# A change to a kernel

A Trainium2 kernel in raw Bass. Each change is traced through the code before it is run; then its result is given, and at the end why.

## The inputs

From the reference program:

~~~python
D_MODEL = 1024
BATCH = 1
SEQ = 1024
DEPTH = 2
GRID_W = 64
CTX_LEN = 256
HEAD_DIM = 64
EPS = 1e-6
NEG_INF = -1e30
A_HEADS = 8
A_KV_HEADS = 2
A_GROUP = A_HEADS // A_KV_HEADS
A_WINDOW = 128
A_BLOCK = 128
A_WIDTH = A_HEADS * HEAD_DIM
A_KV_WIDTH = A_KV_HEADS * HEAD_DIM
ROPE_BASE = 10000.0
B_GROUPS = 4
B_WIDTH = B_GROUPS * HEAD_DIM
CONV_W = 3
R_HEADS = 4
R_WIDTH = R_HEADS * HEAD_DIM
R_CHUNK = 128
F_GROUPS = 4
F_WIDTH = F_GROUPS * HEAD_DIM
N_BRANCH = 4
IN_NAMES = ("a_q", "a_k", "a_v", "a_z", "b_u", "b_b", "b_c", "b_z", "r_q", "r_k", "r_v", "r_z", "f_u", "f_z", "merge")
IN_SIZES = (A_WIDTH, A_KV_WIDTH, A_KV_WIDTH, A_WIDTH, B_WIDTH, B_WIDTH, B_WIDTH, B_WIDTH,
            R_WIDTH, R_WIDTH, R_WIDTH, R_WIDTH, F_WIDTH, F_WIDTH, N_BRANCH * D_MODEL)
IN_WIDTH = sum(IN_SIZES)
CTX_KV_NAMES = ("a_k", "a_v", "r_k", "r_v")
kernel_name = "hybrid_gated_branch_diffusion_trunk"
_drawn_inputs = setup_inputs
def setup_inputs(seed: int = 0) -> dict:
    key = jax.random.key(seed)
    ks = jax.random.split(key, 18)
    f32 = jnp.float32
    def nrm(k, shape, scale):
        return jax.random.normal(k, shape, f32) * scale
    decay_base = jnp.log(2.0 ** (5.0 + jnp.arange(R_HEADS, dtype=f32)) - 1.0)
    return {
        "x": nrm(ks[0], (BATCH, SEQ, D_MODEL), 1.0),
        "c": nrm(ks[1], (BATCH, D_MODEL), 1.0),
        "ctx": nrm(ks[2], (BATCH, CTX_LEN, D_MODEL), 1.0),
        "c_ctx": nrm(ks[3], (D_MODEL,), 1.0),
        "w_ada": nrm(ks[4], (DEPTH, D_MODEL, 3 * D_MODEL), 0.5 * D_MODEL ** -0.5),
        "b_ada": nrm(ks[5], (DEPTH, 3 * D_MODEL), 0.02),
        "norm_pre": 1.0 + nrm(ks[6], (DEPTH, D_MODEL), 0.05),
        "norm_post": 1.0 + nrm(ks[7], (DEPTH, D_MODEL), 0.05),
        "w_in": nrm(ks[8], (DEPTH, D_MODEL, IN_WIDTH), D_MODEL ** -0.5),
        "attn_sink": nrm(ks[9], (DEPTH, A_HEADS), 0.5),
        "conv_w": nrm(ks[10], (DEPTH, CONV_W, B_WIDTH), CONV_W ** -0.5),
        "conv_b": nrm(ks[11], (DEPTH, B_WIDTH), 0.02),
        "ret_decay": decay_base + nrm(ks[12], (DEPTH, 2, R_HEADS), 0.1),
        "w_o_attn": nrm(ks[13], (DEPTH, A_WIDTH, D_MODEL), A_WIDTH ** -0.5),
        "w_o_conv": nrm(ks[14], (DEPTH, B_WIDTH, D_MODEL), B_WIDTH ** -0.5),
        "w_o_ret": nrm(ks[15], (DEPTH, R_WIDTH, D_MODEL), R_WIDTH ** -0.5),
        "w_o_fourier": nrm(ks[16], (DEPTH, F_WIDTH, D_MODEL), F_WIDTH ** -0.5),
        "w_out": nrm(ks[17], (DEPTH, D_MODEL, D_MODEL), D_MODEL ** -0.5),
    }
def setup_inputs(seed=0):
    import zlib
    import numpy as np
    out = dict(_drawn_inputs(seed))
    spreads = {}
    factors = {'norm_post': 2.73, 'attn_sink': 8.0, 'conv_b': 8.0}
    for name, (base, spread) in spreads.items():
        noise = np.random.default_rng([zlib.crc32(name.encode()), seed]).standard_normal(out[name].shape)
        drawn = base * np.exp(spread * noise) if base else spread * noise
        out[name] = __import__('jax').numpy.asarray(drawn.astype(out[name].dtype))
    for name, factor in factors.items():
        out[name] = (out[name] * factor).astype(out[name].dtype)
    return out
~~~

## The kernel

This version passes the check below. Parts that the changes do not touch are left out, as marked.

~~~python
from contextlib import ExitStack
import concourse.bass as bass
from concourse import mybir
import numpy as np
F32 = mybir.dt.float32
F32R = mybir.dt.float32r
BF16 = mybir.dt.bfloat16
ALU = mybir.AluOpType
ACT = mybir.ActivationFunctionType
AX = mybir.AxisListType
P = 128
D = 1024
KT = D // P
SEQ = 1024
CTX = 256
DEPTH = 2
GRID_W = 64
HD = 64
# ... lines 19 to 21 left out
RH = 4
# ... lines 23 to 26 left out
LOOK = 3
ADA_COLS = 3 * D // UNIT
STAGED = 4
SBUF_START = 16512
A_Q, A_K, A_V, A_Z, B_U, B_B, B_C, B_Z, R_Q, R_K, R_V, R_Z, F_U, F_Z, MERGE = (
    0, 4, 5, 6, 10, 12, 14, 16, 18, 20, 22, 24, 26, 28, 30)
Z_A, Z_B, Z_R, Z_F, ZT = 0, 4, 6, 8, 10
FILL = (R_Z, R_Z + 1, F_Z, F_Z + 1)
# ... lines 35 to 37 left out
        self.layer, self.ctx, self.full = layer, ctx, full
# ... lines 39 to 42 left out
        self.NT = self.T // P
# ... lines 44 to 47 left out
        self.opens = ctx and layer == 0
        self.done = 0 if ctx else 1
class Count:
    def __init__(self, eng):
        self.eng, self.n, self.i, self.per = eng, {}, None, {}
    def now(self, name, more=0):
        v = self.n.get(name, 0) + more
        if self.i is not None and self.per.get(name):
            return self.i * self.per[name] + v
        return v
    def take(self, name, by=1):
        self.n[name] = self.n.get(name, 0) + by
        return self.now(name)
    def up(self, name, by=1):
        self.n[name] = self.n.get(name, 0) + by
        return by
    def skip(self, name, by):
        self.n[name] = self.n.get(name, 0) + by
    def loop(self, times, body, **per):
        before = dict(self.n)
# ... lines 68 to 75 left out
def tables():
# ... lines 77 to 108 left out
    small = np.concatenate([np.ones((P, 2), np.float32), (P - 1 - i).astype(np.float32), i.astype(np.float32)], 1)
    out["small"] = small
    return out
def trunk(nc, a, out):
    with ExitStack() as ctx:
        def at(name, shape, offset, dt=F32):
            words = int(np.prod(shape[1:])) * (1 if dt != BF16 else 0.5)
            assert SBUF_START + 4 * (offset + words) <= 229368, name
            return nc.alloc_sbuf_tensor_at(name, shape, dt, offset=SBUF_START + 4 * offset)
        hT = [at("hT_hi", [P, KT, SEQ], 0, F32R), at("hT_lo", [P, KT, SEQ], 8192, F32R)]
        Z = 16384
# ... lines 120 to 124 left out
        W = RAW + 6144
# ... lines 126 to 134 left out
        ident = const("ident", [P, P])
# ... lines 136 to 140 left out
        small = const("small", [P, 4])
        cT = const("cT", [P, 2, KT])
        sT = const("silu_cT", [P, 2, KT])
# ... lines 144 to 147 left out
        lg = const("log_gamma", [P, 2 * RH])
# ... lines 149 to 153 left out
        stat = const("token_stats", [P, 3, 8])
        n_stat = const("norm_stats", [P, 3, 8])
        soft = const("softmax_stats", [P, 4, 4])
# ... lines 157 to 167 stand in the diff
        n_sum = at("ada_sum", [P, 2, 3 * KT], Z + 4192)
        n_bias = at("ada_biasT", [P, 3 * KT], Z + 4240)
        n_post = at("norm_postT", [P, KT], Z + 4264)
        n_gate = at("ada_gateT", [P, 2, KT], Z + 4272)
        n_gate_row = at("ada_gate_row", [P, P], Z + 4288)
        x_keep = at("x_tile_kept", [P, 4, D], Z)
        c_late = at("c_tile_late", [P, 2, D], W + 8192)
        n_sq_late = at("norm_square_late", [P, 4, 256], Z + 8192)
        x_first = at("x_tile_first", [P, 4, D], Z + 4096)
        x_tile = at("x_tile", [P, 4, D], W + 10240)
        m_mask = at("mask_f32", [P, 2, P], W + 10240)
        n_sq = at("norm_square", [P, 4, 512], W + 14336)
        n_tmp = at("norm_tmp", [P, 4, 512], Z + 8192)
        q_first = at("a_q_split", [P, 4, SEQ], W, F32R)
        q_next = at("a_q_split_next", [P, 2, SEQ], W + 15368, F32R)
        q_last = [at(f"a_q_split_last{n}", [P, 512], place, F32R) for n, place in enumerate(
            (Z + 3584, Z + 4096, Z + 4608, Z + 9728))]
        rope_a = at("rope_a", [P, 2, SEQ], W + 13312)
        kx = at("a_kT", [P, 2, 2, SEQ], W + 4096, F32R)
# ... lines 187 to 237 left out
        sq_junk = at("square_junk", [P, 512], Z + 3072)
        sq_junk_late = at("square_junk_late", [P, 512], Z + 4608)
        tmp_blk = [at(f"merge_tmp{b}", [P, 4, 512], Z + b * ZT * 512) for b in range(2)]
        gp_blk = [at(f"gate_row{b}", [P, D], Z + b * ZT * 512 + 2048) for b in range(2)]
        assert Const.top - 0 <= 53210, Const.top
        ps = ctx.enter_context(nc.psum_tensor("ps", [P, 8, 512], F32))
        x_mid = nc.dram_tensor("x_mid", (SEQ, D), F32, kind="Internal").ap()
        c_mid = nc.dram_tensor("c_mid", (CTX, D), F32, kind="Internal").ap()
        gate_rows = nc.dram_tensor("gate_rows", (DEPTH, 2, D), F32, kind="Internal").ap()
        names = (
# ... lines 248 to 254 stand in the diff
            "score", "sink_col", "max", "prob", "one_over", "over_wide", "over_turned", "over_saved", "weighed", "pv",
            "pT_turned0", "pT_turned1", "pT_turned2", "pT_high0", "pT_high1", "pT_high2", "pT_low0", "pT_low1", "pT_low2",
            "a_split_high", "a_split", "v_high", "q_sum", "q_high", "out_low", "out_sum", "gated",
            "ret_exp", "scanned", "ret_qx", "k_turned", "kz", "inc", "inc_saved", "sT", "sc", "ret_y", "ret_y_saved",
# ... lines 259 to 264 left out
        sem = {n: ctx.enter_context(nc.semaphore(n)) for n in names}
        landed = [ctx.enter_context(nc.semaphore(f"w_landed{r}")) for r in range(HEAD_RING)]
        x_in = [ctx.enter_context(nc.semaphore(f"x_in{t}")) for t in range(SEQ // P)]
        ada_in = [ctx.enter_context(nc.semaphore(f"w_ada_in{k}")) for k in range(KT)]
# ... lines 269 to 281 left out
        for layer in range(DEPTH):
# ... lines 283 to 346 left out
        def token_tile(p, t):
            if p.late:
                return c_late[:, t, :]
            if p.kept:
                return x_keep[:, t, :] if t < p.TB else x_post[:, 2 * (t - p.TB):2 * (t - p.TB) + 2, :].rearrange("p h n -> p (h n)")
            if p.ctx or t < p.TB:
                return x_tile[:, t, :] if p.ctx else x_first[:, t, :]
            return x_spare[t - p.TB][:, :, 256:512]
# ... lines 355 to 375 left out
        def _(eng):
# ... lines 377 to 379 left out
            def free_from(u):
# ... lines 381 to 383 left out
                elif u < HEAD_RING and u >= RING:
                    eng.wait_ge(sem["mod_cols"], 1)
                elif u >= HEAD_RING:
                    eng.wait_ge(sem["w_split"], lows + RING - HEAD_RING)
            def load(source, shape=None):
                src = source() if callable(source) else source
# ... lines 390 to 397 left out
                if r < RING:
                    eng.dma_start(dst, src).then_inc(landed[r], tally.up(f"w_landed{r}", 16))
                    return
                for half in range(2):
                    if shape == k4:
                        part, place = src[:, 2 * half:2 * half + 2, :], dst[:, half, :].rearrange("p (k n) -> p k n", n=P)
                    else:
                        part, place = src[:, half, :] if shape else src[:, half * 256:(half + 1) * 256], dst[:, half, :]
                    eng.dma_start(place, part).then_inc(landed[r], tally.up(f"w_landed{r}", 16))
# ... lines 407 to 413 left out
            def cols(w, k0, col, kk=4):
                at_ = slice(col, col + P) if isinstance(col, int) else bass.ds(eng.snap(col), P)
                return w[k0 * P:(k0 + kk) * P, at_].rearrange("(k p) n -> p k n", p=P)
            def tiles(l, first, count):
                w = a["w_in"][l]
                def body(i):
                    for t in range(2):
# ... lines 421 to 433 stand in the diff
                        load(a["dft_c"][:, n * P:(n + 1) * P, :].rearrange("c p n -> p c n"), {"c": 2, "n": 256})
                    return
                for odd in range(2):
# ... lines 437 to 439 left out
            def merge(p, b):
                l = p.layer
# ... lines 442 to 451 left out
                def stage(n):
                    col, k = n // KT, n % KT
                    eng.wait_ge(sem["ada_free"], n + 1)
                    eng.dma_start(n_stage[n % STAGED][:, :], a["w_ada"][l + 1][k * P:(k + 1) * P, col * UNIT:(col + 1) * UNIT]).then_inc(
# ... lines 456 to 464 left out
            for p in passes:
                l = p.layer
                if not p.full:
# ... lines 468 to 476 stand in the diff
                fourier(p)
                for b in range(p.NB):
                    merge(p, b)
        @block.gpsimd
        def _(eng):
# ... lines 482 to 510 left out
            def attention(p):
                pairs, turned_before = p.NT * 4, tally.now("over_turned")
# ... lines 513 to 555 left out
            first = 0
# ... lines 557 to 568 left out
        def _(eng):
# ... lines 570 to 574 left out
            def mm(dst, lhsT, rhs, start, stop):
                return eng.matmul(dst, lhsT, rhs, start=start, stop=stop)
# ... lines 577 to 580 left out
            def three(dst, a_hi, a_lo, b_hi, b_lo, start, stop):
                mm(dst, a_hi, b_hi, start, False)
                mm(dst, a_hi, b_lo, False, False)
                return mm(dst, a_lo, b_hi, False, stop)
            def modulation(l):
# ... lines 586 to 599 stand in the diff
                eng.wait_ge(sem["hT_pre"], tally.take("hT_pre"))
                for t in range(p.TB):
                    last = eng.transpose(ps[:, bank, t * P:(t + 1) * P],
                                         token_cols(p, b * p.TB + t, k), ident[:, :])
                last.then_inc(sem["turned"], tally.up("turned"))
# ... lines 605 to 610 stand in the diff
                    eng.wait_ge(sem[name], tally.now(name))
                slots = []
                for n in range(4):
# ... lines 614 to 617 left out
                    for k in range(4):
                        w = slice(k * P, (k + 1) * P)
# ... lines 620 to 685 left out
            def turn_values(p, t, before):
# ... lines 687 to 689 left out
                src = buf[raw_no[p.n, t] % 2]
# ... lines 691 to 694 left out
            def attention(p):
# ... lines 696 to 722 left out
                pairs, probs = len(steps) // 2, tally.now("prob")
                def turn_over(g):
# ... lines 725 to 729 left out
                    eng.transpose(ps[:, 6, 2 * P:3 * P], over_cols[p.s][:, g % 2, :], ident[:, :]).then_inc(
# ... lines 731 to 744 left out
                def values(g, c):
# ... lines 746 to 756 left out
                    for j in range(2 * c, 2 * c + chunk(p, qb, c)):
                        v = vx[:, lo + j, kv, :, :] if j < hi - lo else vc[:, j - (hi - lo), kv, :, :]
                        mm(dst, v, pT_hi[:, j, heads_of(g), :], j == 0, False)
                        last = mm(dst, v, pT_lo[:, j, heads_of(g), :], False, j == count - 1)
# ... lines 761 to 763 left out
                for g in range(pairs + 3):
                    if g < pairs:
                        scores(2 * g)
# ... lines 767 to 774 stand in the diff
                        turn_over(g - 2)
                    if 0 < g <= pairs:
                        turn(g - 1, 2)
                        turn(g - 1, 0)
                        turn(g - 1, 1)
            def late_keys(after, p):
                eng.wait_ge(sem["raw_free"], 2 + raw_no[after.n, A_V] + 1)
                for i, n in enumerate(outside_in(p)):
                    for j in range(2):
                        last = eng.transpose(ps[:, 4 + i, j * P:(j + 1) * P], rk_late[:, j, n * P:(n + 1) * P], ident[:, :])
# ... lines 785 to 793 left out
            def ret_scores(p, i):
# ... lines 795 to 799 left out
                last.then_inc(sem["sT"], tally.up("sT"))
# ... lines 801 to 872 left out
            def latent_fourier(p):
                for j in range(2):
                    eng.wait_ge(sem["folded"], tally.take("folded"))
                    for x in range(p.heads):
                        side, rows = x // 2, slice(x % 2 * P, (x % 2 + 1) * P)
                        for c in range(2):
                            cols = slice(j * 256 + c * P, j * 256 + (c + 1) * P)
# ... lines 880 to 967 left out
                            eng.wait_ge(sem["hT_pre"], tally.now("hT_pre", 4))
# ... lines 969 to 993 left out
            for p in passes:
# ... lines 995 to 1006 left out
                if p.ctx:
                    norm(p)
                    pe_goes_on(eng, tally)
                    eng.wait_ge(sem["hT_pre"], tally.now("hT_pre", 4))
# ... lines 1011 to 1021 left out
                    project(p, 4)
                stage_end(eng, tally, "pe")
# ... lines 1024 to 1029 stand in the diff
                fill = filler(p)
                fill_in(fill, 2 * p.NB)
                turn_values(p, R_V, A_V)
# ... lines 1033 to 1047 left out
        def _(eng):
# ... lines 1049 to 1058 left out
            def act(dst, src, func=ACT.Copy, **kw):
                return eng.activation(dst, src, func, **kw)
            def split_high(count):
                for _ in range(count):
                    if split[0] >= total_units:
                        return
                    u, r = split[0], split[0] % RING
                    split[0] += 1
                    eng.wait_ge(landed[raw_slot(u)], tally.take(f"w_landed{raw_slot(u)}", 16 if raw_slot(u) < RING else 32))
# ... lines 1068 to 1080 stand in the diff
                eng.dma_start(sink[:, :], a["attn_sink"][l:l + 1, :].partition_broadcast(P).rearrange("p a n -> p (a n)")).then_inc(sem["small_in"], tally.up("small_in", 16))
                eng.dma_start(decay[:, :], a["ret_decay"][l:l + 1].rearrange("a d h -> a (d h)").partition_broadcast(P)
                     .rearrange("p a n -> p (a n)")).then_inc(sem["small_in"], tally.up("small_in", 16))
            def log_gamma(step):
                if step == 0:
                    eng.wait_ge(sem["log_one"], tally.take("log_one"))
                    act(lt[:, 1, :], lt[:, 0, :], ACT.Exp, scale=-1.0).then_inc(sem["log_exp"], tally.up("log_exp"))
                elif step == 1:
                    eng.wait_ge(sem["log_one"], tally.take("log_one"))
                    act(lt[:, 3, :], lt[:, 2, :], ACT.Ln).then_inc(sem["log_ln"], tally.up("log_ln"))
                else:
                    eng.wait_ge(sem["log_gamma"], tally.take("log_gamma"))
                    for d in range(2):
                        act(zeta[:, d, :], lg[:, d * RH:(d + 1) * RH], ACT.Exp, scale=small[:, 2 + d:3 + d]).then_inc(sem["act_own"], tally.up("act_own"))
# ... lines 1095 to 1111 stand in the diff
                eng.dma_start(dst, src if len(dst.shape) == 2 else src.rearrange("p (a n) -> p a n", n=256)).then_inc(
                    x_in[t], tally.up(f"x_in{t}", 16))
            def tokens(p, b):
                for t in range(b * p.TB, (b + 1) * p.TB):
                    load_tokens(p, t)
            def square(p, t):
                eng.wait_ge(x_in[t], tally.now(f"x_in{t}"))
# ... lines 1119 to 1128 left out
            def squares(p, b):
                for t in range(b * p.TB, (b + 1) * p.TB):
                    square(p, t)
                root(p, b)
            def high(p, b, k):
                eng.wait_ge(sem["hT_pre"], tally.take("hT_pre"))
# ... lines 1135 to 1139 left out
            def evacuate(p, t, dst, func=ACT.Copy, **kw):
# ... lines 1141 to 1150 left out
                first = 6 + tile_no[p.n, t] % 2 if p.late else fill_bank(p, t) if t in FILL else 2 * (tile_no[p.n, t] % 2)
                act(dst, banks(first, p), func, **kw).then_inc(sem["proj_out"], tally.up("proj_out"))
            def queries_high(p, t):
                src = buf[raw_no[p.n, A_Q + t] % 2]
# ... lines 1155 to 1163 left out
                            last.then_inc(sem["act_own"], tally.up("act_own"))
# ... lines 1165 to 1184 left out
                eng.activation(kc[:, :, 0, :], kd_c[:, :, :], ACT.Copy).then_inc(sem["act_own"], tally.up("act_own"))
# ... lines 1186 to 1191 left out
            def attention(p):
# ... lines 1193 to 1227 left out
                pairs = len(steps) // 2
# ... lines 1229 to 1246 left out
                    act(xi[:, h, :], r_tab[:, 4, :], ACT.Exp, scale=lgd[:, h:h + 1]).then_inc(sem["act_own"], tally.up("act_own"))
                for h in range(RH):
                    act(r_e[:, h, 0, :], r_tab[:, 0, :], ACT.Exp, scale=lg[:, h:h + 1]).then_inc(sem["act_own"], tally.up("act_own"))
# ... lines 1250 to 1264 left out
                def squares(i):
                    eng.wait_ge(sem["ret_mean"], tally.take("ret_mean"))
                    for h in range(RH):
                        if tally.now("ret_square"):
                            eng.wait_ge(sem["ret_square"], tally.now("ret_square"))
                        act(r_sq[:, :], r_y[:, order[i], h, :], ACT.Square,
                            accum_out=r_stat[:, 3, order[i] * RH + h:order[i] * RH + h + 1]).then_inc(
                                sem["ret_square"], tally.up("ret_square"))
# ... lines 1273 to 1278 left out
                            sem["act_own"], tally.up("act_own"))
# ... lines 1280 to 1312 left out
                eng.wait_ge(sem["gate_out"], tally.now("gate_out"))
# ... lines 1314 to 1408 left out
                        sem["gate_out"], tally.up("gate_out", 16))
# ... lines 1410 to 1424 left out
                    act(stat[:, 2, 0:p.TB], stat[:, 1, 4:4 + p.TB], ACT.Sqrt).then_inc(sem["act_own"], tally.up("act_own"))
                    eng.wait_ge(sem["act_own"], tally.now("act_own"))
# ... lines 1427 to 1456 left out
            for p in passes:
# ... lines 1458 to 1484 left out
                sink_column(p, 0)
                if p.kept:
                    states(passes[p.n - 1])
# ... lines 1488 to 1493 stand in the diff
                decay_tables()
                tile_range(p, B_B, R_Q)
# ... lines 1496 to 1517 left out
        def _(eng):
            tally = Count(eng)
            eng.sem_inc(sem["hT_pre"], tally.up("hT_pre", 4))
# ... lines 1521 to 1528 left out
            def tt(dst, x, y, op=ALU.mult):
                return eng.tensor_tensor(dst, x, y, op)
            def constants():
                eng.wait_ge(sem["const_in"], tally.take("const_in", 48))
                eng.tensor_copy(ident_r[:, :], ident[:, :]).then_inc(sem["dve_own"], tally.up("dve_own"))
                eng.tensor_copy(mask_r[:, :, :], m_mask[:, :, :]).then_inc(sem["dve_own"], tally.up("dve_own"))
                eng.wait_ge(sem["dve_own"], tally.now("dve_own"))
            def log_gamma(step):
                if step:
                    log_gamma_next(step)
                    return
                eng.tensor_scalar(lt[:, 1, :], decay[:, :], -1.0, None, ALU.mult).then_inc(sem["dve_own"], tally.up("dve_own"))
                eng.wait_ge(sem["dve_own"], tally.now("dve_own"))
                tt(lt[:, 0, :], decay[:, :], lt[:, 1, :], ALU.max).then_inc(sem["log_one"], tally.up("log_one"))
            def log_gamma_next(step):
                if step == 3:
                    eng.wait_ge(sem["zeta_exp"], tally.take("zeta_exp"))
                    eng.tensor_scalar(zeta[:, :, :], zeta[:, :, :], SCALE, None, ALU.mult).then_inc(sem["dve_own"], tally.up("dve_own"))
# ... lines 1547 to 1550 left out
                eng.wait_ge(sem["log_exp"], tally.take("log_exp"))
                eng.tensor_scalar(lt[:, 2, :], lt[:, 1, :], 1.0, None, ALU.add).then_inc(sem["log_one"], tally.up("log_one"))
                eng.wait_ge(sem["log_one"], tally.now("log_one"))
                eng.tensor_scalar(lt[:, 4, :], lt[:, 2, :], -1.0, None, ALU.add).then_inc(sem["dve_own"], tally.up("dve_own"))
                eng.wait_ge(sem["dve_own"], tally.now("dve_own"))
                tt(lt[:, 4, :], lt[:, 1, :], lt[:, 4, :], ALU.subtract).then_inc(sem["dve_own"], tally.up("dve_own"))
                eng.wait_ge(sem["dve_own"], tally.now("dve_own"))
                eng.reciprocal(lt[:, 5, :], lt[:, 2, :]).then_inc(sem["dve_own"], tally.up("dve_own"))
                eng.wait_ge(sem["dve_own"], tally.now("dve_own"))
                tt(lt[:, 4, :], lt[:, 4, :], lt[:, 5, :]).then_inc(sem["dve_own"], tally.up("dve_own"))
                eng.wait_ge(sem["dve_own"], tally.now("dve_own"))
            def log_gamma_last():
                eng.wait_ge(sem["log_ln"], tally.take("log_ln"))
                tt(lt[:, 4, :], lt[:, 4, :], lt[:, 3, :], ALU.add).then_inc(sem["dve_own"], tally.up("dve_own"))
                eng.wait_ge(sem["dve_own"], tally.now("dve_own"))
                eng.tensor_scalar(lt[:, 5, :], decay[:, :], 0.0, None, ALU.min).then_inc(sem["dve_own"], tally.up("dve_own"))
                eng.wait_ge(sem["dve_own"], tally.now("dve_own"))
                tt(lg[:, :], lt[:, 5, :], lt[:, 4, :], ALU.subtract).then_inc(sem["dve_own"], tally.up("dve_own"))
                eng.wait_ge(sem["dve_own"], tally.now("dve_own"))
                eng.tensor_copy(lgd[0:HD, :], lg[0:HD, 0:RH]).then_inc(sem["dve_own"], tally.up("dve_own"))
                eng.wait_ge(sem["dve_own"], tally.now("dve_own"))
                eng.tensor_copy(lgd[HD:P, :], lg[HD:P, RH:2 * RH]).then_inc(sem["log_gamma"], tally.up("log_gamma"))
            def next_modulation():
                cols = n_cols[:, :, :, :].rearrange("p n c r -> p (n c) r")
                for s in range(2):
                    tt(n_sum[:, s, :], cols[:, :, s], n_bias[:, :], ALU.add).then_inc(sem["dve_own"], tally.up("dve_own"))
                eng.wait_ge(sem["dve_own"], tally.now("dve_own"))
                for s in range(2):
                    ins = tt(n_gate[:, s, :], n_sum[:, s, 2 * KT:3 * KT], n_post[:, :])
                    ins.then_inc(sem["gate_cols"], tally.up("gate_cols")) if s else ins.then_inc(sem["dve_own"], tally.up("dve_own"))
                for s in range(2):
                    eng.tensor_copy(mod[:, s, 1, :], n_sum[:, s, 0:KT]).then_inc(sem["dve_own"], tally.up("dve_own"))
                    eng.scalar_tensor_tensor(mod[:, s, 0, :], n_sum[:, s, KT:2 * KT], 1.0, gpre[:, :],
# ... lines 1584 to 1606 stand in the diff
                eng.tensor_scalar(n_stat[:, 1, at_], n_stat[:, 0, at_], 1.0 / D, EPS, ALU.mult, ALU.add).then_inc(sem["mean"], tally.up("mean"))
            def one_over_root(p, b):
                at_ = slice(b * p.TB, (b + 1) * p.TB)
                eng.wait_ge(sem["root"], tally.take("root"))
                eng.reciprocal(n_stat[:, 0, at_], n_stat[:, 2, at_]).then_inc(sem["dve_own"], tally.up("dve_own"))
                eng.wait_ge(sem["dve_own"], tally.now("dve_own"))
            def scale_tile(p, t):
                eng.tensor_scalar(token_tile(p, t), token_tile(p, t), n_stat[:, 0, t:t + 1], None, ALU.mult).then_inc(sem["normed"], tally.up("normed"))
            def scaled(p, b):
                mean(p, b)
                one_over_root(p, b)
                if p.kept:
                    eng.wait_ge(sem["x_out"], 16 * (passes[0].NT + p.NT))
                for t in range(b * p.TB, (b + 1) * p.TB):
                    scale_tile(p, t)
            def shift(p, b, k, bank):
# ... lines 1623 to 1625 left out
                eng.tensor_scalar(n_tmp[:, k % 4, 0:p.BW], ps[:, bank, 0:p.BW], mod[:, p.s, 0, k:k + 1],
                                  mod[:, p.s, 1, k:k + 1], ALU.mult, ALU.add).then_inc(sem["hT_pre"], tally.up("hT_pre"))
            def low_part(p, b, k):
                c = slice(p.h0 + b * p.BW, p.h0 + (b + 1) * p.BW)
                eng.wait_ge(sem["hT_high"], tally.take("hT_high"))
                ins = tt(hT[1][:, k, c], n_tmp[:, k % 4, 0:p.BW], hT[0][:, k, c].bitcast(F32), ALU.subtract)
                name = "hT_low_odd" if k % 2 else "hT_low"
                ins.then_inc(sem[name], tally.up(name))
# ... lines 1634 to 1646 left out
                                               mod[:, p.s, 1, k:k + 1], ALU.mult, ALU.add).then_inc(sem["hT_pre"], tally.up("hT_pre"))
# ... lines 1648 to 1654 left out
            def to(p, t, outs, last=True):
                src = buf[raw_no[p.n, t] % 2]
# ... lines 1657 to 1659 left out
                    eng.stream_shuffle(turned[:, 0:p.T], src[:, 0:p.T], [(i + 16) % 32 for i in range(32)]).then_inc(sem["dve_own"], tally.up("dve_own"))
                    eng.wait_ge(sem["dve_own"], tally.now("dve_own"))
                    table = rope_a if t <= A_K else rope
                    tt(src[:, 0:p.T], src[:, 0:p.T], table[:, 0, :]).then_inc(sem["dve_own"], tally.up("dve_own"))
                    tt(turned[:, 0:p.T], turned[:, 0:p.T], table[:, 1, :]).then_inc(sem["dve_own"], tally.up("dve_own"))
                    eng.wait_ge(sem["dve_own"], tally.now("dve_own"))
                for n, (dst, row, rows) in enumerate(outs):
                    x = src[row:row + rows, 0:p.T]
                    ins = eng.tensor_copy(dst, x) if p.ctx else tt(dst, x, turned[row:row + rows, 0:p.T], ALU.add)
                    ins.then_inc(sem["raw_free"], tally.up("raw_free")) if last and n == len(outs) - 1 else ins.then_inc(sem["dve_own"], tally.up("dve_own"))
            def split_queries(p, t):
                src = buf[raw_no[p.n, A_Q + t] % 2]
# ... lines 1672 to 1675 left out
                for hh in range(2):
                    rows, other = slice(hh * HD, hh * HD + HD), slice(HD - hh * HD, P - hh * HD)
                    for dst, n0, n in queries(2 * t + hh, p.T):
                        ins = tt(dst[other, :], src[rows, n0:n0 + n], dst[rows, :].bitcast(F32), ALU.subtract)
# ... lines 1680 to 1684 left out
                    eng.tensor_copy(dst[:, 0:4, :], ps[:, 4, :].rearrange("p (n d) -> p n d", d=P)).then_inc(sem["dve_own"], tally.up("dve_own"))
# ... lines 1686 to 1690 left out
            def a_keys(p):
# ... lines 1692 to 1697 left out
                eng.wait_ge(sem["dve_own"], tally.now("dve_own"))
                for which in range(2):
                    outs = halves(kx[:, 0, which, :], kx[:, 1, which, :])
                    for n, (dst, row, rows) in enumerate(outs):
                        src = key[row:row + rows, :]
                        if which == 0:
                            ins = eng.tensor_copy(dst, src)
                        else:
                            high = kx[row:row + rows, row // HD, 0, :]
                            ins = tt(dst, src, high.bitcast(F32), ALU.subtract)
                        name = "raw_free" if which and n == len(outs) - 1 else "dve_own"
                        ins.then_inc(sem[name], tally.up(name))
                    eng.wait_ge(sem["dve_own"], tally.now("dve_own"))
# ... lines 1711 to 1735 left out
                    sem["dve_own"], tally.up("dve_own"))
                tt(vc[:, :, :, 1, :], v_c[:, :, :].rearrange("p t (k d) -> p t k d", k=2),
                   vc[:, :, :, 0, :].bitcast(F32), ALU.subtract).then_inc(sem["a_split"], tally.up("a_split"))
            def attention(p):
# ... lines 1740 to 1764 left out
                def add_halves(g):
# ... lines 1766 to 1768 left out
                    for half in range(2):
                        rows = slice(half * HD, half * HD + HD)
                        ins = tt(o_sum[rows, g % 2, :, :], ps[0:HD, 7, :].rearrange("p (h n) -> p h n", h=4)[:, half::2, :],
                                 o_low[:, half::2, :], ALU.add)
                        ins.then_inc(sem["out_sum"], tally.up("out_sum")) if half else ins.then_inc(
                            sem["dve_own"], tally.up("dve_own"))
                if p.ctx:
                    context_low()
                pairs, groups = len(steps) // 2, len(steps) // 4
                for g in range(pairs + 3):
                    if 1 < g <= pairs + 1:
                        low(g - 2, 2)
                    if g < pairs:
                        maximum(2 * g)
                    if 1 < g <= pairs + 1:
                        low(g - 2, 0)
                    if 0 < g <= pairs:
                        one_over(g - 1)
                    if 1 < g <= pairs + 1:
                        low(g - 2, 1)
                    if g < pairs:
# ... lines 1790 to 1795 stand in the diff
                eng.wait_ge(sem["gated"], tally.now("gated"))
            def convolution(p):
                for j in range(2):
                    src = buf[raw_no[p.n, B_C + j] % 2]
                    placed(p, B_C + j)
                    eng.memset(c_cu[:, j, 1:2], 0.0).then_inc(sem["dve_own"], tally.up("dve_own"))
                    eng.memset(c_cu[:, j, 2 + p.T:3 + p.T], 0.0).then_inc(sem["dve_own"], tally.up("dve_own"))
                    tt(c_cu[:, j, 2:2 + p.T], src[:, 0:p.T], c_u[:, j, 0:p.T]).then_inc(sem["raw_free"], tally.up("raw_free"))
                    eng.wait_ge(sem["raw_free"], tally.now("raw_free"))
                    eng.wait_ge(sem["dve_own"], tally.now("dve_own"))
                    y, u = c_y[:, j, 0:p.T], c_cu[:, j, :]
                    eng.tensor_scalar(y, u[:, 1:1 + p.T], convw[:, j, 0:1], convw[:, j, 3:4], ALU.mult, ALU.add).then_inc(sem["dve_own"], tally.up("dve_own"))
                    eng.wait_ge(sem["dve_own"], tally.now("dve_own"))
                    eng.scalar_tensor_tensor(y, u[:, 2:2 + p.T], convw[:, j, 1:2], y, ALU.mult, ALU.add).then_inc(sem["dve_own"], tally.up("dve_own"))
                    eng.wait_ge(sem["dve_own"], tally.now("dve_own"))
                    eng.scalar_tensor_tensor(y, u[:, 3:3 + p.T], convw[:, j, 2:3], y, ALU.mult, ALU.add).then_inc(sem["dve_own"], tally.up("dve_own"))
                    eng.wait_ge(sem["dve_own"], tally.now("dve_own"))
                    tt(y, y, c_b[:, j, 0:p.T]).then_inc(sem["dve_own"], tally.up("dve_own"))
                    eng.wait_ge(sem["dve_own"], tally.now("dve_own"))
# ... lines 1815 to 1818 left out
            def decay_tables():
# ... lines 1820 to 1824 left out
                tt(dt_[:, :, :], r_e[:, :, 0, :], r_e[:, :, 1, :], ALU.add).then_inc(sem["dve_own"], tally.up("dve_own"))
            def decayed(p, i):
                eng.wait_ge(sem["sT"], tally.take("sT"))
                if i > 1:
                    eng.wait_ge(sem["ret_y"], tally.take("ret_y"))
                for h in range(2):
                    ins = tt(r_sc[:, i % 2, h::2, :],
                             ps[:, h, 0:2 * P].rearrange("p (j n) -> p j n", j=2), dt_[:, h::2, :])
                    ins.then_inc(sem["sc"], tally.up("sc")) if h else ins.then_inc(sem["dve_own"], tally.up("dve_own"))
# ... lines 1834 to 1842 left out
            def states(p):
# ... lines 1844 to 1852 left out
                for i in range(p.NT):
                    eng.wait_ge(sem["k_turned"], tally.take("k_turned"))
                    k = ps[:, i % 2 + (4 if p.late else 0), 0:RH * HD].rearrange("p (h d) -> p h d", h=RH)
                    for d in range(2):
                        ins = tt(r_kz[:, i % 2, :, d, :], k, zeta[:, d, :].unsqueeze(2).to_broadcast([P, RH, HD]))
# ... lines 1858 to 1872 left out
            def retention(p):
# ... lines 1874 to 1905 left out
                def fold(j):
                    if not p.ctx:
                        placed(p, F_U + j)
                        first, second = f_u[:, j, 0:512], f_u[:, j, 512:1024]
                        tt(f_fold[:, j, 0, :], first, second, ALU.add).then_inc(sem["dve_own"], tally.up("dve_own"))
                        tt(f_fold[:, j, 1, :], first, second, ALU.subtract).then_inc(sem["dve_own"], tally.up("dve_own"))
                        for side in range(2):
# ... lines 1913 to 1919 left out
                            for c in range(2):
                                ins = tt(f_sides[:, j, side, c, 1:256], ahead, back, ALU.subtract if c != side else ALU.add)
# ... lines 1922 to 2169 left out
~~~

## The check

Each version is built for the chip and then run in the instruction-level simulator with its race detector on. The run must end, and the outputs must be finite and agree with the reference within bounds. A version can fail by a data race, a semaphore race, a deadlock, NaN or inf, wrong values, a read of memory that it has not written, or a refusal by the build. The simulator fills memory that was never written with NaN and refuses most reads of bytes that still belong to an earlier tile.

## Change 1, to the kernel above

~~~diff
--- before.py
+++ after.py
@@ -157,11 +157,15 @@
         rope = at("rope", [P, 2, SEQ], W + 14336)
         buf = [at("proj_raw0", [P, SEQ], W + 10240), at("proj_raw1", [P, SEQ], W + 11264)]
         turned = at("rope_turned", [P, SEQ], W + 12288)
-        w_ada = at("w_ada", [P, KT, 3 * D], 0)
-        m_rows = at("mod_rows", [P, 3 * D], W)
-        m_bias = at("mod_bias", [P, 3 * D], W + 3072)
-        m_gpost = at("mod_gpost", [P, D], W + 6144)
-        m_gate = at("mod_gate", [P, D], W + 7168)
+        w_ada = [at(f"w_ada{k}", [P, 2 * D], place) for k, place in enumerate(
+            (*(Z + 2048 * k for k in range(5)), W + 6144, W + 8192, W + 16384))]
+        w_gate = [at(f"w_ada_gate{n}", [P, KT, SEQ], 8192 * n)[:, :, 0:512] for n in range(2)]
+        m_rows = at("mod_rows", [P, 3, 512], W)
+        m_bias = at("mod_bias", [P, 2 * D], W + 3072)
+        m_part = at("mod_part", [P, 2, 512], W + 5120)
+        g_bias = at("gate_bias", [P, KT, SEQ], 0)[:, 0:4, 512:768]
+        g_post = at("gate_post", [P, KT, SEQ], 0)[:, 4:8, 512:768]
+        m_gate = at("mod_gate", [P, KT, SEQ], 8192)[:, 0:4, 512:768]
         n_stage = [at(f"ada_w{n}", [P, UNIT], Z + 1536 + 512 * n) for n in range(STAGED)]
         n_part = [at(f"ada_part{s}", [P, 4, P], place) for s, place in enumerate((Z + 3584, Z + 4448))]
         n_cols = at("ada_cols", [P, ADA_COLS, 4, 2], Z + 4096)
@@ -248,7 +252,7 @@
             "act_own", "dve_own",
             "w_high", "w_split", "w_slot", "w_used",
             "const_in", "c_in", "small_in", "gate_out", "x_out", "rope_in", "ret_in", "head_in", "post_in",
-            "silu_c", "mod_rows", "mod_saved", "mod_cols", "gate_made", "log_exp", "log_one", "log_ln",
+            "silu_c", "mod_rows", "mod_saved", "mod_cols", "scale_sum", "scale_copied", "gate_rows", "gate_made", "gate_in", "w_gate_in", "log_exp", "log_one", "log_ln",
             "log_gamma", "zeta_exp",
             "square", "mean", "root", "normed", "turned", "hT_pre", "hT_high", "hT_low", "hT_low_odd",
             "proj_out", "raw_free", "v_turned",
@@ -421,13 +425,24 @@
                         for u in range(2):
                             load(cols(w, 4 * u, i * (2 * P) + (first + t) * P), k4)
                 rounds(count // 2, body, 4)
-            def ada(layer, k):
-                if k > 1:
-                    eng.wait_ge(ada_in[k - 2], 16)
-                eng.dma_start(w_ada[:, k, :], a["w_ada"][layer][k * P:(k + 1) * P, :]).then_inc(ada_in[k], 16)
+            def constants():
+                eng.dma_start(cT[:, :, :], a["c_cols"]).then_inc(sem["c_in"], tally.up("c_in", 16))
+                eng.dma_start(ident[:, :], a["ident"]).then_inc(sem["const_in"], tally.up("const_in", 16))
+                eng.dma_start(small[:, :], a["small"]).then_inc(sem["const_in"], tally.up("const_in", 16))
+                eng.dma_start(m_mask[:, :, :], a["mask"]).then_inc(sem["const_in"], tally.up("const_in", 16))
             def modulation(p):
                 for k in range(KT):
-                    ada(p.layer, k)
+                    if k > 1:
+                        eng.wait_ge(ada_in[k - 2], 16)
+                    eng.dma_start(w_ada[k][:, :], a["w_ada"][p.layer][k * P:(k + 1) * P, 0:2 * D]).then_inc(ada_in[k], 16)
+                    if k == 2:
+                        for t in range(p.NT):
+                            eng.dma_start(token_tile(p, t), a["ctx"][0][t * P:(t + 1) * P, :]).then_inc(x_in[t], 16)
+            def gate_slices(p):
+                for k in range(KT):
+                    for n in range(2):
+                        eng.dma_start(w_gate[n][:, k, :], a["w_ada"][p.layer][k * P:(k + 1) * P, 2 * D + n * 512:2 * D + (n + 1) * 512]).then_inc(
+                            sem["w_gate_in"], tally.up("w_gate_in", 16))
             def fourier(p):
                 if p.ctx:
                     for n in range(2):
@@ -468,9 +483,12 @@
                     tiles(l, A_K, 2)
                     tiles(l, R_K, 4)
                     continue
+                if p.ctx:
+                    constants()
+                    modulation(p)
                 tiles(l, A_Q, 2)
                 if p.ctx:
-                    modulation(p)
+                    gate_slices(p)
                 tiles(l, A_Q + 2, F_U - 2)
                 tiles(l, F_Z, 2)
                 tiles(l, F_U, 2)
@@ -586,14 +604,27 @@
                 eng.wait_ge(sem["silu_c"], tally.take("silu_c"))
                 for k in range(KT):
                     eng.wait_ge(ada_in[k], 16)
-                    for n in range(6):
-                        ins = mm(ps[0:2, n, :], sT[:, :, k], w_ada[:, k, n * 512:(n + 1) * 512], k == 0, k == KT - 1)
+                    for n in range(3):
+                        ins = mm(ps[0:2, n, :], sT[:, :, k], w_ada[k][:, n * 512:(n + 1) * 512], k == 0, k == KT - 1)
                         if k == KT - 1:
                             ins.then_inc(sem["mod_rows"], tally.up("mod_rows"))
-                eng.wait_ge(sem["mod_saved"], tally.take("mod_saved", 6))
-                for c in range(2 * KT):
-                    last = eng.transpose(ps[:, 6, 2 * c:2 * c + 2], m_rows[0:2, c * P:(c + 1) * P], ident[0:2, 0:2])
+                eng.wait_ge(sem["scale_copied"], tally.take("scale_copied"))
+                for c in range(4):
+                    for s in range(2):
+                        col, w = 2 * (12 + c) + s, slice(c * P, (c + 1) * P)
+                        mm(ps[:, 3, col:col + 1], m_part[:, s, w], small[:, 0:1], True, False)
+                        mm(ps[:, 3, col:col + 1], m_bias[0:1, 3 * 512 + c * P:3 * 512 + (c + 1) * P], small[0:1, 0:1], False, True)
+                eng.wait_ge(sem["mod_saved"], tally.take("mod_saved", 3))
+                for c in range(12):
+                    last = eng.transpose(ps[:, 3, 2 * c:2 * c + 2], m_rows[0:2, c // 4, c % 4 * P:(c % 4 + 1) * P], ident[0:2, 0:2])
                 last.then_inc(sem["mod_cols"], tally.up("mod_cols"))
+            def gate_products(i):
+                if i == 0:
+                    eng.wait_ge(sem["w_gate_in"], tally.take("w_gate_in", 16 * 2 * KT))
+                k, n = i // 2, i % 2
+                last = mm(ps[0:2, 2 * n, :], sT[:, :, k], w_gate[n][:, k, :], k == 0, k == KT - 1)
+                if k == KT - 1:
+                    last.then_inc(sem["gate_rows"], tally.up("gate_rows"))
             def turn_tokens(p, b, k, bank):
                 if k == 0:
                     eng.wait_ge(sem["normed"], tally.take("normed", p.TB))
@@ -605,6 +636,8 @@
             def norm(p):
                 for b in range(p.done, p.NB):
                     for k in range(KT):
+                        if p.opens and k == 3:
+                            eng.wait_ge(sem["hT_pre"], tally.now("hT_pre", 2))
                         turn_tokens(p, b, k, k % 4)
             def first_tiles(p):
                 for name in () if p.kept else ("hT_low", "hT_low_odd"):
@@ -767,8 +800,12 @@
                     if g > 2:
                         values(g - 3, 0)
                         values(g - 3, 1)
+                    if p.opens and g < KT:
+                        gate_products(2 * g)
                     if g < pairs:
                         scores(2 * g + 1)
+                    if p.opens and g < KT:
+                        gate_products(2 * g + 1)
                     if g > 2:
                         values(g - 3, 2)
                     if 1 < g <= pairs + 1:
@@ -1024,6 +1061,8 @@
                 attention(p)
                 pe_goes_on(eng, tally)
                 eng.wait_ge(sem["prob"], tally.take("prob", 2))
+                if p.opens:
+                    eng.wait_ge(sem["gate_made"], tally.take("gate_made"))
                 project(p, 8)
                 pe_goes_on(eng, tally)
                 project(p, 6)
@@ -1068,13 +1107,10 @@
                     eng.wait_ge(sem["w_used"], tally.take("w_used"))
                     act(split_like(w_hi[:, r, :], u), raw_unit(u)).then_inc(sem["w_high"], tally.up("w_high"))
             def constants():
-                eng.dma_start(cT[:, :, :], a["c_cols"]).then_inc(sem["c_in"], tally.up("c_in", 16))
-                eng.dma_start(ident[:, :], a["ident"]).then_inc(sem["const_in"], tally.up("const_in", 16))
-                eng.dma_start(m_mask[:, :, :], a["mask"]).then_inc(sem["const_in"], tally.up("const_in", 16))
-                eng.dma_start(small[:, :], a["small"]).then_inc(sem["const_in"], tally.up("const_in", 16))
-                eng.wait_ge(sem["c_in"], tally.now("c_in"))
+                small_tables(0)
+                eng.dma_start(m_bias[0:2, :], a["b_ada"][0:1, 0:2 * D].partition_broadcast(2).rearrange("p a n -> p (a n)")).then_inc(sem["small_in"], tally.up("small_in", 16))
+                eng.wait_ge(sem["c_in"], tally.take("c_in", 16))
                 act(sT[:, :, :], cT[:, :, :], ACT.Silu).then_inc(sem["silu_c"], tally.up("silu_c"))
-                split_high(LOOK)
             def small_tables(l):
                 eng.dma_start(gpre[:, :], a["norm_pre_cols"][l]).then_inc(sem["small_in"], tally.up("small_in", 16))
                 eng.dma_start(convw[:, :, :], a["conv_cols"][l]).then_inc(sem["small_in"], tally.up("small_in", 16))
@@ -1095,17 +1131,24 @@
                     act(gch[:, :], lgd[:, :], ACT.Exp, scale=float(P)).then_inc(sem["zeta_exp"], tally.up("zeta_exp"))
             def modulation(p):
                 l = p.layer
-                small_tables(l)
-                eng.dma_start(m_bias[0:2, :], a["b_ada"][l:l + 1, :].partition_broadcast(2).rearrange("p a n -> p (a n)")).then_inc(sem["small_in"], tally.up("small_in", 16))
-                eng.dma_start(m_gpost[0:2, :], a["norm_post"][l:l + 1, :].partition_broadcast(2).rearrange("p a n -> p (a n)")).then_inc(sem["small_in"], tally.up("small_in", 16))
-                eng.wait_ge(sem["small_in"], tally.now("small_in"))
+                for t in range(p.NT):
+                    tally.skip(f"x_in{t}", 16)
+                squares(p, 0)
                 for step in range(3):
                     log_gamma(step)
-                tokens(p, 0)
-                squares(p, 0)
+                eng.wait_ge(sem["scale_sum"], tally.take("scale_sum"))
+                for s in range(2):
+                    if s:
+                        eng.wait_ge(sem["scale_sum"], tally.take("scale_sum"))
+                    act(m_part[:, s, :], ps[:, 4 + s, :]).then_inc(sem["act_own" if s == 0 else "scale_copied"],
+                                                                   tally.up("act_own" if s == 0 else "scale_copied"))
+                split_high(LOOK)
+                for row, src in ((g_bias, a["b_ada"][l:l + 1, 2 * D:3 * D]), (g_post, a["norm_post"][l:l + 1, :])):
+                    eng.dma_start(row[0:2, :, :], src.partition_broadcast(2).rearrange("p a (c n) -> p (a c) n", n=256)).then_inc(
+                        sem["gate_in"], tally.up("gate_in", 16))
+            def save_gate(l):
                 eng.wait_ge(sem["gate_made"], tally.take("gate_made"))
-                eng.dma_start(gate_rows[l], m_gate[0:2, :]).then_inc(sem["gate_out"], tally.up("gate_out", 16))
-                eng.wait_ge(sem["gate_out"], tally.now("gate_out"))
+                eng.dma_start(gate_rows[l].rearrange("s (c n) -> s c n", n=256), m_gate[0:2, :, :]).then_inc(sem["gate_out"], tally.up("gate_out", 16))
             def load_tokens(p, t):
                 src = ((a["ctx"][0] if p.ctx else a["x"][0]) if p.layer == 0 else (c_mid if p.ctx else x_mid))[t * P:(t + 1) * P, :]
                 dst = token_tile(p, t)
@@ -1488,6 +1531,8 @@
                 tile_range(p, B_U - 1, B_U)
                 stage_end(eng, tally, "act")
                 attention(p)
+                if p.opens:
+                    save_gate(p.layer)
                 stage_end(eng, tally, "act")
                 eng.dma_start(r_tab[:, :, :], a["ret"]).then_inc(sem["ret_in"], tally.up("ret_in", 16))
                 tile_range(p, B_U, B_B)
@@ -1584,23 +1629,45 @@
                                                   ALU.add, ALU.mult).then_inc(sem["dve_own"], tally.up("dve_own"))
             def modulation(p):
                 eng.wait_ge(sem["silu_c"], tally.take("silu_c"))
-                eng.wait_ge(sem["small_in"], tally.take("small_in", 16 * 6))
-                for step in range(4):
+                scale_sums(0, 3)
+                eng.wait_ge(sem["small_in"], tally.take("small_in", 16 * 5))
+                for step in range(2):
                     log_gamma(step)
+                scale_sums(3, 4)
+                log_gamma(2)
                 scaled(p, 0)
-                for n in range(6):
+                scale_sums(4, 5)
+                log_gamma(3)
+                scale_sums(5, KT)
+                for n in range(3):
                     eng.wait_ge(sem["mod_rows"], tally.take("mod_rows"))
-                    c = slice(n * 512, (n + 1) * 512)
-                    tt(m_rows[0:2, c], ps[0:2, n, :], m_bias[0:2, c], ALU.add).then_inc(sem["mod_saved"], tally.up("mod_saved"))
-                eng.wait_ge(sem["mod_saved"], tally.now("mod_saved"))
-                tt(m_gate[0:2, :], m_rows[0:2, 2 * D:3 * D], m_gpost[0:2, :]).then_inc(sem["gate_made"], tally.up("gate_made"))
+                    tt(m_rows[0:2, n, :], ps[0:2, n, :], m_bias[0:2, n * 512:(n + 1) * 512], ALU.add).then_inc(sem["mod_saved"], tally.up("mod_saved"))
                 eng.wait_ge(sem["mod_cols"], tally.take("mod_cols"))
-                cols = ps[:, 6, 0:4 * KT].rearrange("p (k s) -> p k s", s=2)
+                cols = ps[:, 3, 0:4 * KT].rearrange("p (k s) -> p k s", s=2)
                 for s in range(2):
                     eng.tensor_copy(mod[:, s, 1, :], cols[:, 0:KT, s]).then_inc(sem["dve_own"], tally.up("dve_own"))
                     eng.scalar_tensor_tensor(mod[:, s, 0, :], cols[:, KT:2 * KT, s], 1.0, gpre[:, :],
                                                   ALU.add, ALU.mult).then_inc(sem["dve_own"], tally.up("dve_own"))
                 eng.wait_ge(sem["dve_own"], tally.now("dve_own"))
+            def scale_sums(first, last):
+                for k in range(first, last):
+                    eng.wait_ge(ada_in[k], 16)
+                    for s in range(2):
+                        w, name = w_ada[k][:, 3 * 512:4 * 512], "scale_sum" if k == KT - 1 else "dve_own"
+                        if k == 0:
+                            ins = eng.tensor_scalar(ps[:, 4 + s, :], w, sT[:, s, 0:1], None, ALU.mult)
+                        else:
+                            ins = eng.scalar_tensor_tensor(ps[:, 4 + s, :], w, sT[:, s, k:k + 1], ps[:, 4 + s, :], ALU.mult, ALU.add)
+                        ins.then_inc(sem[name], tally.up(name))
+                    eng.wait_ge(sem["dve_own"], tally.now("dve_own"))
+            def gate_row_products():
+                eng.wait_ge(sem["gate_in"], tally.take("gate_in", 32))
+                eng.wait_ge(sem["gate_rows"], tally.take("gate_rows", 2))
+                for n in range(2):
+                    tt(m_gate[0:2, 2 * n:2 * n + 2, :], ps[0:2, 2 * n, :].rearrange("p (c m) -> p c m", m=256),
+                       g_bias[0:2, 2 * n:2 * n + 2, :], ALU.add).then_inc(sem["dve_own"], tally.up("dve_own"))
+                eng.wait_ge(sem["dve_own"], tally.now("dve_own"))
+                tt(m_gate[0:2, :, :], m_gate[0:2, :, :], g_post[0:2, :, :]).then_inc(sem["gate_made"], tally.up("gate_made"))
             def mean(p, b):
                 at_ = slice(b * p.TB, (b + 1) * p.TB)
                 eng.wait_ge(sem["square"], tally.take("square", p.TB))
@@ -1790,6 +1857,8 @@
                         maximum(2 * g + 1)
                     if g > 2 and g % 2 == 0:
                         add_halves((g - 3) // 2)
+                    if p.opens and g == pairs:
+                        gate_row_products()
                 tally.skip("over_wide", pairs)
                 tally.skip("over_saved", pairs)
                 tally.skip("gated", groups)
~~~

### Trace

1. Diff in order.
- `w_ada` becomes eight `[P, 2*D]` tiles: five at Z, then W+6144, W+8192, W+16384. `w_gate`, `g_bias`, `g_post` and `m_gate` are views inside the hT regions. `m_rows` and `m_bias` shrink; `m_part` is added at W+5120.
- New semaphores: scale_sum, scale_copied, gate_rows, gate_in, w_gate_in.
- The sync queue takes over the constants and the context token loads; `gate_slices` is new.
- TensorE: rows in banks 0 to 2, columns in bank 3, `gate_products` in banks 0 and 2, an hT_pre wait at k == 3, and a gate_made wait.
- ScalarE: constants, `modulation` and `save_gate`; the small_in wait and `tokens(p, 0)` leave `modulation`.
- VectorE: `scale_sums` into banks 4 and 5, then `gate_row_products`.

2. Sizes in words. m_rows takes W to W+1536, m_bias W+3072 to W+5120, m_part W+5120 to W+6144. w_ada[5] ends at W+8192, w_ada[6] at W+10240, and w_ada[7] covers W+16384 to W+18432. The Z tiles end at Z+10240. `n_sq` is W+14336 to W+16384, so it meets w_ada[7] only at an edge. `x_tile` covers W+10240 to W+14336. The modulation tiles named here do not overlap one another.

3. Column sums, VectorE. For k=0 the two `tensor_scalar` instructions write banks 4 and 5, and for k=1..7 `scalar_tensor_tensor` adds. PSUM is fp32, and each instruction has one PSUM tensor input plus w in SBUF; the `[P, 1]` scalar is in SBUF. The Trainium skill's PSUM page allows at most one PSUM tensor input on VectorE, and pointer scalars do not count. Each k ends by waiting for dve_own, so the next k reads settled sums. At k=7 both increments go to scale_sum, and ScalarE waits 1, copies s=0, waits 2, copies s=1. Both increments come from one queue in order. Legal and ordered.

4. Bank 3, TensorE. For c=0..3 and s=0,1, col is 24 to 31. The first product (K=128, ones in `small[:, 0:1]`) starts, and the second (K=1 bias) accumulates into the same column. The next start clears the bank's bits but not the data, and no earlier column is added to again. Transposes then fill columns 0 to 23 from 12 chunks. VectorE reads 32 columns, 0:KT as shift and KT:2KT as scale: chunk index 2*(12+c)+s matches. Is the bias landed? scale_copied follows scale_sum, whose VectorE producer stands after `small_in` of 80, that is gpre, convw, two more small tables and m_bias if the count is 5. The printed lines show gpre, convw, sink, decay and m_bias; the unprinted lines hold the rest, and the old count was 6 with m_gpost, so 5 agrees.

5. Bank 3 again in `norm`: k=0..2 use banks 0 to 2, already read because mod_saved reached 3 before the transposes. k=3 would overwrite the columns VectorE reads, but `eng.wait_ge(sem["hT_pre"], tally.now("hT_pre", 2))` demands later VectorE shifts, which stand behind those copies and the dve_own wait. `turn_tokens` takes one hT_pre per call, so the wait stays reachable: shifts 0 and 1 need only the first transposes. Closed.

6. Token loads. The removed `tokens(p, 0)` on ScalarE stood after the three `log_gamma` steps, the last of which waits for `log_gamma`, an increment made by VectorE. The new loads stand on the sync queue:
`if k == 2: for t in range(p.NT): eng.dma_start(token_tile(p, t), ...)`.
The trips are k=0: no wait, load; k=1: no wait, load; k=2: wait ada_in[0] ≥ 16, load w_ada[2], then load t=0 and t=1 with no further wait. For the opening context pass, taking its unprinted late and kept flags as false, `token_tile` gives `x_tile[:, t, :]`, so t=0 fills W+10240 to W+11264.

7. Who else owns W+10240? `m_mask = at("mask_f32", [P, 2, P], W + 10240)`, 256 words, W+10240 to W+10496. It lies wholly inside the t=0 tile. `eng.dma_start(m_mask[:, :, :], a["mask"])` writes it, in sync's `constants()` just before `modulation(p)`. VectorE reads it in `eng.tensor_copy(mask_r[:, :, :], m_mask[:, :, :])` after const_in reaches 48.

8. Question: does anything hold the t=0 load until that copy is done? Between the mask load and the token load the sync queue has only the ada_in[0] wait. ada_in[0] is raised by a weight DMA, which depends on neither const_in nor any VectorE instruction. The sync queue does not wait for dve_own, log_one or log_gamma there. Formerly the log_gamma wait carried that order, if VectorE runs `constants()` ahead of `modulation`, whose call line is left out. That wait no longer precedes the load.

9. Is queue order enough between the two DMA writes? The Trainium skill's DMA page says completion is not FIFO per issuing engine and that DMAs sharing an engine are not ordered, so the mask load may land after the token load too. The read is worse placed: VectorE's copy has no edge at all to the sync queue. The 1 MiB weight load of k=0 probably takes long enough for the copy to have run, but that is timing, not order.

10. Could the unprinted flags rescue it? If the pass were late, its tile would be `c_late` at W+8192, the bytes of w_ada[6], loaded at k=6 with only ada_in[4] awaited; if kept, `x_keep` at Z is w_ada[0] and w_ada[1]. Every branch available to a context pass collides with something.

11. Gate part. w_gate uses hT columns 0:512, while g_bias, g_post and m_gate use 512:768. `gate_products` runs i=0..15 inside `g < KT`; gate_rows gets 2, and VectorE waits 2 at g == pairs. gate_made has one increment and is awaited by both TensorE and ScalarE. The context's hT columns and the score banks are in left-out lines, so bank sharing cannot be settled there.

12. Weighing: arithmetic, column layout and semaphore counts hold in the printed places, and values would probably come out right on the likely timing. The fault met first, on every schedule as far as ordering goes, is the token load over `m_mask` without a wait for its copy. The race detector should report unordered accesses at W+10240.

Verdict before the run: it fails with a data race (chance of passing: 7 in 100).

### Result

The version failed with a data race.

~~~text
RaceCondition: Single-core race (core 0)
WRITE(x_tile_116) without proper synchronization with prior op READ(mask_f32_117) which is DVE instruction #2, but this WRITE is only synchronized with DVE instructions through #0. The current op is SDMA packets on HWDGE queue of SP (qSPDynamicHW) engines 0,1,2,3,4,5,6,7,8,9,10,11,12,13,14,15 (#7 on engine 0).
Prior Instruction I-18528 : DVE TensorCopy out=[dt.float32r@mask_r_60_set:[[256, 128], [1, 256]]] in=[dt.float32@mask_f32_117_set:[[256, 128], [1, 256]]]  update:S[dve_own]++1
Current Instruction I-203 :  SP DMACopy out=[dt.float32@x_tile_116_set:[[4096, 128], [1, 1024]]] in=[dt.float32@in_ctx_set:[[1024, 128], [1, 1024]]] queue=qSPDynamicHW mode=Copy oob_is_err=True cce_op=AluOpType.bypass single_packet=False ant_dge_precooked=True  update:S[x_in0]+=16
~~~

## Trying a fix

Steps 6 to 9 found it: I-203 loads `x_tile` over `m_mask`, unordered after I-18528. The `k == 2` token loads need `dve_own` at 2. Separately, ScalarE's `squares(p, 0)` likely waits for `mean` before supplying `log_exp`, which VectorE awaits before `mean`; `root` must follow `log_gamma`.

~~~diff
--- before.py
+++ after.py
@@ -437,4 +437,5 @@
                     eng.dma_start(w_ada[k][:, :], a["w_ada"][p.layer][k * P:(k + 1) * P, 0:2 * D]).then_inc(ada_in[k], 16)
                     if k == 2:
+                        eng.wait_ge(sem["dve_own"], 2)
                         for t in range(p.NT):
                             eng.dma_start(token_tile(p, t), a["ctx"][0][t * P:(t + 1) * P, :]).then_inc(x_in[t], 16)
@@ -1134,7 +1135,9 @@
                 for t in range(p.NT):
                     tally.skip(f"x_in{t}", 16)
-                squares(p, 0)
+                for t in range(p.TB):
+                    square(p, t)
                 for step in range(3):
                     log_gamma(step)
+                root(p, 0)
                 eng.wait_ge(sem["scale_sum"], tally.take("scale_sum"))
                 for s in range(2):
~~~

VectorE's two constant copies raise `dve_own` to 2, and its own wait orders all later increments after them. The sync wait therefore orders the mask load and its read before the token writes. Its three inputs are already queued, so it cannot deadlock. Moving `root` past the logarithms breaks the likely `mean` and `log_exp` cycle while keeping early squares. Remaining risk lies in left-out bank sharing, gate storage reuse, and any earlier `dve_own` increment. Chance of passing: 70 in 100.

The patched version passed the check.

The run confirms that the patched version passes the simulator's check; it was not run on a chip. The `dve_own` wait cures the race; it also holds back the sync queue's later weight loads until the mask copy is done. The try's "so it cannot deadlock" needs more than the three queued inputs: VectorE must also reach its `constants()` copies without waiting for something that the sync queue issues later. That call's place is in left-out lines, and the passing run bears it out. That the count of 2 covers both copies rests partly on left-out lines. The `root` hunk does too, and no run tested either hunk alone, so its deadlock is not proven.

## Why change 1 failed

The deciding rule is that a write on one queue may reuse bytes that another queue reads only when it is ordered after their last read, here by a semaphore wait. It is in the message, and the Trainium skill's overview agrees that engines need semaphores between them.

In the earlier kernel `tokens(p, 0)` followed `log_gamma(2)` on ScalarE, whose `log_gamma` wait comes from VectorE. VectorE's `constants()` call is unprinted but presumably preceded it.

The rule for the likely second fault is that two in-order queues must not each wait for an increment that the other issues later. Before the change both engines finished the steps that exchange `log_exp` before they came to the mean and the root.

On a chip, late copying would put token data into the mask. The 1 MiB weight load probably hides this, but it was not run.

The trace in hindsight. Steps 6 to 8 decided the race.

Step 3 is false at "each instruction has one PSUM tensor input": at k=0 `tensor_scalar` reads only `w`, from SBUF, and only k=1 to 7 read PSUM. The rule is kept either way.

Step 4 is false at "the unprinted lines hold the rest": `gpre`, `convw`, `sink`, `decay` and `m_bias` are all printed and already make five, or 80.

Step 5 counts one shift too many at "shifts 0 and 1": VectorE starts `hT_pre` with `tally.up("hT_pre", 4)`. After three takes the wait is for 3 + 2 = 5, so one shift, k=0, suffices.

Step 9's "the mask load may land after the token load too" overlooks the `ada_in[0]` wait: each DMA engine's completion increment lands only after that engine's earlier writes, so if the mask load and the k=0 weight load both run on all 16 engines, the mask has landed by then. The patched version no longer depends on that, since the mask's landing precedes the copy that the new wait follows.

Step 10 guessed at unprinted flags; the message's `x_tile` settles that. Step 11's bank sharing was left open; the patched version keeps that code and passed in the simulator.

Step 12's "semaphore counts hold" checked counts but not the order of waits across ScalarE and VectorE. The trace never compared `squares(p, 0)` ahead of `log_gamma(step)` on one with `scaled(p, 0)` behind it on the other.

To carry over. When a load moves to another queue, list the tiles sharing its destination's bytes and find what orders the load on the new queue after their last reads and writes; the old queue's waits do not move with it. When calls are reordered on one engine, match their waits against the other engine's order.
